# A change to a kernel

A Trainium2 kernel in raw Bass. Each change is traced through the code before it is run; then its result is given, and at the end why.

## The inputs

From the reference program:

~~~python
D_MODEL = 1024
BATCH = 1
SEQ = 256
DEPTH = 1
HEAD_DIM = 64
N_HEADS_A = 8
N_KV_A = 2
GQA_GROUP = N_HEADS_A // N_KV_A
N_HEADS_B = 8
WIDTH_A = N_HEADS_A * HEAD_DIM
WIDTH_B = N_HEADS_B * HEAD_DIM
KV_WIDTH_A = N_KV_A * HEAD_DIM
IN_WIDTH = WIDTH_A + 2 * KV_WIDTH_A + 3 * WIDTH_B
D_FF = 2816
CONV_WIDTH = 3
GRID_W = 64
ROPE_THETA = 10000.0
ROPE_AXIS_DIM = HEAD_DIM // 2
Q_BLOCK = 128
DIL_BLOCK = 64
DILATED_PATTERNS = ((128, 1), (512, 4), (2048, 16))
NORM_EPS = 1e-6
NEG_INF = -1e30
DEPTH_2 = 2
CTX_LEN = 256
ATT_HEADS = 8
ATT_HEAD_DIM = 64
ATT_QK_DIM = ATT_HEADS * 2 * ATT_HEAD_DIM
ATT_V_DIM = ATT_HEADS * 2 * ATT_HEAD_DIM
ROPE_BASE = 10000.0
ROPE_PAIRS = ATT_HEAD_DIM // 4
SSD_D_INNER = 2 * D_MODEL
SSD_HEAD_DIM = 64
SSD_HEADS = SSD_D_INNER // SSD_HEAD_DIM
SSD_GROUPS = 8
SSD_STATE = 128
SSD_CONV = 5
SSD_CHUNK = 128
SSD_CONV_DIM = SSD_D_INNER + 2 * SSD_GROUPS * SSD_STATE
D_FF_2 = 4 * D_MODEL
N_BRANCH = 2
N_MOD = 6
_drawn_inputs = setup_inputs
def setup_inputs(seed=0):
    out = dict(first_inputs(seed))
    for name, value in second_inputs(seed + 1).items():
        if name != "x":
            out[name + "_2"] = value
    return out
def setup_inputs(seed=0):
    import zlib
    import numpy as np
    out = dict(_drawn_inputs(seed))
    spreads = {}
    factors = {'conv_b': 4.52,
     'norm_mix_g_2': 4.553,
     'conv_b_2': 8.0,
     'ssd_d_2': 8.0,
     'ssd_norm_g_2': 7.683,
     'lambda_q1_2': 4.79,
     'lambda_k1_2': 8.0,
     'lambda_q2_2': 8.0,
     'lambda_k2_2': 8.0,
     'attn_subln_g_2': 8.0}
    for name, (base, spread) in spreads.items():
        noise = np.random.default_rng([zlib.crc32(name.encode()), seed]).standard_normal(out[name].shape)
        drawn = base * np.exp(spread * noise) if base else spread * noise
        out[name] = __import__('jax').numpy.asarray(drawn.astype(out[name].dtype))
    for name, factor in factors.items():
        out[name] = (out[name] * factor).astype(out[name].dtype)
    return out
~~~

## The kernel

This version passes the check below. Parts that the changes do not touch are left out, as marked.

~~~python
from contextlib import ExitStack, contextmanager
import numpy as np
import concourse.bass as bass
from concourse import mybir
F32 = mybir.dt.float32
F32R = mybir.dt.float32r
ALU = mybir.AluOpType
ACT = mybir.ActivationFunctionType
AX = mybir.AxisListType
P = 128
SEQ = 256
T = 2 * SEQ
D = 1024
KT = D // P
LT = SEQ // P
TT = T // P
HD = 64
HEADS = 8
D_FF = 2816
FFT = D_FF // P
# ... lines 21 to 23 left out
GROUPS = 8
GH = 4
GW = GH * HD
SSD_HEADS = 32
# ... lines 28 to 30 left out
N_MOD = 48
SLOTS = 4
SLAB = 2048
C_Z, C_X, C_B, C_C, C_DT, C_GA, C_GS = 3072, 5120, 7168, 8192, 9216, 9280, 10304
def shape_constants():
# ... lines 36 to 48 left out
    col = np.tile(np.arange(64, dtype=np.float32), 4)
# ... lines 50 to 57 left out
    cols = [ident, heads, ones, turn(16), turn(32),
            (i > j), (i < j), (i <= j), (i >= j),
            np.cos(ang1), np.sin(ang1), np.cos(ang2), np.sin(ang2)]
# ... lines 61 to 66 left out
class Counts:
    def __init__(self, eng):
        self.eng, self.n, self.i, self.per = eng, {}, None, {}
    def skip(self, sem, k=1):
        self.n[sem.name] = self.n.get(sem.name, 0) + k
# ... lines 72 to 76 left out
    def made(self, sem, k=1):
        self.skip(sem, k)
        return sem, k
    def need(self, sem, k=1):
        self.skip(sem, k)
        return sem, self.value(sem)
    def sofar(self, sem):
        return sem, self.value(sem)
# ... lines 85 to 96 left out
def two_blocks(nc, a, const, out):
    with ExitStack() as ctx:
# ... lines 99 to 102 left out
        PS = ctx.enter_context(nc.psum_tensor("PS", [P, 8, 512], F32))
# ... lines 104 to 106 left out
        with ExitStack() as plain:
# ... lines 108 to 112 left out
            xT = work("xT", KT, T)
            hT = work("hT", KT, T)
# ... lines 115 to 120 left out
        R = ctx.enter_context(nc.sbuf_tensor("rounded", [P, n_work], F32R))
# ... lines 122 to 137 left out
        rows, pieces = {}, []
# ... lines 139 to 162 left out
        V = sb("V", [P, n_rows])
        def col(name, j=0):
            return V[:, rows[name] + j:rows[name] + j + 1]
# ... lines 166 to 175 left out
        mod = sb("mod", [P, N_MOD, 2])
        mod_in = sb("mod_in", [P, N_MOD, 2])
        ctanh_b = sb("ctanh_b", [P, T])
        amix = sb("amix", [P, KT, 2])
        amlp = sb("amlp", [P, KT, 2])
        hgate = sb("hgate", [P, KT, 2])
        eps = sb("eps", [P, 1])
        spare = sb("spare", [P, 1])
        stat = sb("stat", [P, 256])
        by_head = sb("by_head", [P, TT, 7 * SSD_HEADS])
        dt, dta, wst = (by_head[:, :, n * 64:(n + 1) * 64] for n in range(3))
# ... lines 187 to 193 stand in the diff
        slot_loaded = [sem(f"slot_loaded{s}") for s in range(SLOTS)]
        mod_ready = sem("mod_ready")
        mod_copied = sem("mod_copied")
        mod_turned = sem("mod_turned")
# ... lines 198 to 200 left out
        dve_freed = sem("dve_freed")
        turned = sem("turned")
        turned_freed = sem("turned_freed")
        fence = sem("fence")
# ... lines 205 to 212 stand in the diff
            sem, ("head_sq", "head_ms", "head_rms", "head_normed", "rot_ready", "rot_done"))
        s_ready, max_ready, p_ready, a_ready, t_ready, at_ready, o_ready, o_done = map(
            sem, ("s_ready", "max_ready", "p_ready", "a_ready", "t_ready", "at_ready", "o_ready", "o_done"))
        y_summed, tok_rms, tok_scaled = map(sem, ("y_summed", "tok_rms", "tok_scaled"))
        conv_mid, taps_done, gate_act = map(sem, ("conv_mid", "taps_done", "gate_act"))
        dt_abs, dt_exp, dt_one, dt_ln, dta_ready, dec_ready, dec_exp = map(
            sem, ("dt_abs", "dt_exp", "dt_one", "dt_ln", "dta_ready", "dec_ready", "dec_exp"))
        conv_tanh, chan_ready, z_tanh = map(sem, ("conv_tanh", "chan_ready", "z_tanh"))
# ... lines 221 to 227 left out
        hi_ready = sem("hi_ready")
        lo_ready = sem("lo_ready")
# ... lines 230 to 232 left out
        relu_ready, squared = map(sem, ("relu_ready", "squared"))
        gated, out_ready, stored = map(sem, ("gated", "out_ready", "stored"))
# ... lines 235 to 241 left out
        def aside(buf, cols):
# ... lines 243 to 275 left out
        mix_at = [slabs_at("big2"), [AT["mid_a"] + SLAB, AT["big1"] + SLAB] + slabs_at("big2")]
        first_q = [slabs_at("mid_v"), [AT["mid_a"] + SLAB, AT["mid_a"]]]
        gate_at = [slabs_at("big2"), slabs_at("big2") + [AT["big1"] + 2 * SLAB, AT["big1"] + 3 * SLAB]]
        mlp_at = [slabs_at("mid_o"), slabs_at("mid_a") + [AT["mid_o"] + SLAB, AT["mid_o"]]]
        first_mlp = [[AT["big1"] + 2 * SLAB, AT["big1"] + 3 * SLAB], mlp_at[1][0:2]]
        out_sq = [view(big1, 0, KT, T), view(mid_v, SLAB, KT, SEQ)]
        h_hi, h_lo = view(R, AT["mid_o"], KT, T), view(R, AT["big2"] + KT * T, KT, T)
# ... lines 283 to 294 left out
        hm_hi = [view(R, AT["mid_v"], KT, T), view(R, AT["mid_v"], KT, SEQ)]
        hm_lo = view(R, AT["hT"], KT, T)
# ... lines 297 to 338 left out
        def _(sp):
# ... lines 340 to 355 left out
            def freed(slab):
# ... lines 357 to 412 left out
            halves = FFT // 2
# ... lines 414 to 417 left out
            for l in range(LAYERS):
# ... lines 419 to 430 left out
                after = [1, 2, 4, per_group]
# ... lines 432 to 444 left out
                with sp.Fori(1, GROUPS) as g:
                    for q in range(4):
                        s = (s0 + q) % SLOTS
                        sp.wait_ge(tile_ready, g * per_group + (total[0] + after[q] - per_group))
                        for dst, src in group_parts(s, q, g):
                            sp.dma_start(dst, src).then_inc(slot_loaded[s], 16)
# ... lines 451 to 479 left out
        def _(pe):
# ... lines 481 to 533 left out
            def split_weights(hi_at, lo_at, kt, width, k, place=None):
                s, n = slab[0] % SLOTS, splits[0]
                hi_at = hi_at if place is None else [place]
                slab[0] += 1
                splits[0] += 1
                c.skip(slot_loaded[s], k)
# ... lines 540 to 546 stand in the diff
                def work(j, i):
                    if rest:
                        w_hi, w_lo = split_weights(hi_at, lo_at, kt, width, 16 * loads)
                        passes = [(w_hi, rhs), (w_hi, rest), (w_lo, rhs)]
                    else:
                        passes = [(slot(weights(16 * loads), kt, width), rhs)]
                    half = j % halves
                    for m in range(per_slab):
                        b = tile[0] % 4
                        if half == 0:
                            ring_wait(freed)
                        for k in range(kt):
                            for n_pass, (w, x) in enumerate(passes):
                                mm = pe.matmul(PS[:, b, 0:cols], w[:, k, m * P:(m + 1) * P], x(half * kt + k),
                                               start=(half == 0 and k == 0 and n_pass == 0),
                                               stop=(half == halves - 1 and k == kt - 1 and n_pass == len(passes) - 1))
                        if half == halves - 1:
                            mm.then_inc(*c.made(tile_ready))
                            tile[0] += 1
# ... lines 566 to 573 stand in the diff
                        row_ready()
                        for m, b in enumerate(banks):
                            if k == 0 and m % 2 == 0:
                                parts.append(split_weights(hi_at, lo_at, kt, width, 16 * loads, first_at[m // 2]))
                            w_hi, w_lo = parts[m // 2]
                            for n_pass, (w, x) in enumerate(((w_hi, rhs), (w_hi, rest), (w_lo, rhs))):
                                mm = pe.matmul(PS[:, b, 0:cols], w[:, k, m % 2 * P:(m % 2 + 1) * P], x(k),
# ... lines 581 to 590 stand in the diff
                s0 = slab[0]
                assert body % SLOTS == 0 or n // body < 2
                per = [(slot_loaded[(s0 + q) % SLOTS], 16 * loads * len(range(q, body, SLOTS))) for q in range(SLOTS)]
                per += [(tile_ready, moved), (freed, moved)]
                bodies(n, body, work, per + [(split_ready, body)] * (rest is not None))
                ring_end(freed)
            def to_tokens(n, width, n_tok, freed, parts=None, hi_at=None, after=None):
                ring_begin(freed)
                def work(j, i):
# ... lines 600 to 604 left out
                    for t in range(n_tok):
                        b = tile[0] % 4
                        ring_wait(freed)
# ... lines 608 to 619 left out
            def mean_square(k, sq, cols):
                pe.wait_ge(*c.need(squares))
                mm = pe.matmul(PS[:, 4, 0:cols], ones, sq[:, k, 0:cols], start=(k == 0), stop=(k == KT - 1))
                if k == KT - 1:
                    mm.then_inc(*c.made(mean_sq))
            def one_behind(sq, cols, halves=1):
                def after(n):
# ... lines 627 to 630 left out
            def rows(n=1):
                return lambda: pe.wait_ge(*c.need(lo_ready, n))
# ... lines 633 to 657 left out
            pe.wait_ge(*c.need(scaled, KT))
# ... lines 659 to 737 left out
            turn_begin()
            for f in range(KT):
                turn([o1[:, t, f * P:(f + 1) * P] for t in range(LT)])
            turn_end()
# ... lines 742 to 755 stand in the diff
                in_parts = dict(rest=lambda k: h_lo[:, k, 0:q_cols], hi_at=mix_at[l])
                hi = lambda k: h_hi[:, k, 0:q_cols]
                to_features(4, hi, q_cols, act_freed, row_ready=rows(), first_at=first_q[l], **in_parts)
                to_features(4, lambda k: h_hi[:, k, :], T, act_freed, rest=lambda k: h_lo[:, k, :], hi_at=mix_at[l])
# ... lines 760 to 823 left out
                to_features(4, lambda k: att_hi[l][:, k, :], q_cols, dve_freed, rest=lambda k: att_lo[l][:, k, :],
                            hi_at=mix_at[l], after=decay_sums)
# ... lines 826 to 831 left out
                pe.wait_ge(*c.need(lo_ready, KT))
                def product(n, parts=range(2)):
# ... lines 834 to 836 left out
                    if parts[0] == 0:
# ... lines 838 to 840 left out
                        if freed_before[n]:
                            pe.wait_ge(*c.need(dve_freed, freed_before[n]))
# ... lines 843 to 951 left out
                pe.wait_ge(*c.need(dve_freed, 3))
# ... lines 953 to 962 left out
                to_features(4, lambda k: hs_hi[:, k, 0:q_cols], q_cols, act_freed, rest=lambda k: hs_lo[:, k, 0:q_cols],
                            hi_at=gate_at[l])
                to_features(KT, lambda k: y_hi[l][:, k, :], q_cols, dve_freed, kt=YT, width=P,
                            rest=lambda k: y_lo(l, k), hi_at=gate_at[l])
                pe.wait_ge(*c.need(lo_ready, KT))
                c.skip(gated, KT)
                to_features(4, lambda k: merged_hi[l][:, k, :], q_cols, dve_freed, rest=lambda k: merged_lo[l][:, k, :],
# ... lines 970 to 976 stand in the diff
                if l == 0:
                    for half in range(2):
                        to_features(HIDT // 4, h_of, T, lo_ready, **h_parts, **(first_row if half == 0 else {}))
                        to_features(KT, hid_of, T, dve_freed, kt=YT, width=P, body=KT, **hid_parts,
                                    after=one_behind(hT, T) if half else None)
                else:
                    to_features(HIDT // 2, h_of, SEQ, lo_ready, **h_parts, **first_row)
                    to_features(2 * KT, hid_of, SEQ, dve_freed, kt=YT, width=P, halves=2, body=2 * KT, **hid_parts,
                                after=one_behind(hT, SEQ, 2))
            mean_square(KT - 1, hT, SEQ)
            turn_begin()
            for b in range(2):
                pe.wait_ge(*c.need(scaled, 4))
# ... lines 990 to 992 left out
        def _(act):
# ... lines 994 to 1006 left out
            def norm(cols):
                for k in range(KT):
                    act.activation(hT[:, k, 0:cols], xT[:, k, 0:cols], ACT.Square).then_inc(*c.made(squares))
# ... lines 1010 to 1016 stand in the diff
                if k == KT - 2:
                    act.activation(spare[:, 0:1], eps[:, 0:1], ACT.Sqrt)
                act.activation(sq[:, k, 0:cols], xT[:, k, 0:cols], ACT.Square).then_inc(*c.made(squares))
            def round_first(slabs, n, at):
                act.wait_ge(*slab_loaded[slabs[n]])
                act.activation(view(R, at[n], SLAB), ring[:, slabs[n] % SLOTS, :], ACT.Copy).then_inc(*c.made(round_ready))
            def unload(dst, cols, func=ACT.Copy, scale=1.0):
# ... lines 1024 to 1026 left out
                act.activation(dst, PS[:, b:b + 1, 0:cols], func, scale=scale).then_inc(*c.made(act_freed))
# ... lines 1028 to 1034 left out
            def round_slab(slabs, n, at, size=SLAB):
                if n >= len(slabs):
                    return
                act.wait_ge(*slab_loaded[slabs[n]])
                if n >= len(at):
                    act.wait_ge(*slab_used[slabs[n - len(at)]])
                round_part(n, at, slabs[n], size)
# ... lines 1042 to 1044 left out
            def turned_to(dst, n, gain=None, freed=turned_freed):
# ... lines 1046 to 1048 left out
                if gain is None:
                    act.activation(dst, PS[:, b, 0:n], ACT.Copy).then_inc(*c.made(freed))
                else:
                    act.activation(dst, PS[:, b, 0:n], ACT.Copy, scale=gain).then_inc(*c.made(freed))
# ... lines 1053 to 1057 left out
            act.wait_ge(*c.sofar(turned_freed))
# ... lines 1059 to 1062 left out
            for e, name in enumerate(("c_2", "c_ctx_2")):
                act.activation(craw[:, :, e], V[:, rows[name]:rows[name] + KT], ACT.Copy).then_inc(*c.made(act_step))
            act.wait_ge(*c.sofar(act_step))
            act.activation(ctan[:, :, :], craw[:, :, :], ACT.Tanh, scale=0.5).then_inc(*c.made(cond_tanh))
# ... lines 1067 to 1069 left out
            def unload_head(j):
# ... lines 1071 to 1074 left out
                act.activation(raw1[:, j, :], PS[:, b, 0:SEQ], ACT.Copy).then_inc(*c.made(act_freed))
            def head_roots(n):
                act.wait_ge(*c.need(head_ms))
                act.activation(sq1[:, 2 * n:2 * n + 2, :], PS[:, 4 + n % 4, :].rearrange("p (a b) -> p a b", a=2), ACT.Sqrt,
                               scale=1.0 / HD, bias=eps[:, 0:1]).then_inc(*c.made(head_rms))
# ... lines 1080 to 1094 left out
            def exp1(u):
# ... lines 1096 to 1098 left out
                for e in range(2):
                    src = PS[:, 2 * (u % 2) + e, 0:SEQ] if UNITS1[u][0] == "A" else atmp[:, u % 2, e * SEQ:(e + 1) * SEQ]
                    ins = act.activation(prob[:, u % 2, e * SEQ:(e + 1) * SEQ], src, ACT.Exp,
                                         bias=stat[:, 2 * u + e:2 * u + e + 1], accum_out=stat[:, 64 + 2 * u + e:65 + 2 * u + e])
                    if e:
                        ins.then_inc(*c.made(p_ready))
            def weightsT(u, n):
# ... lines 1106 to 1108 left out
                act.activation(amatT[:, u % 2, 0:n], PS[:, 6, 0:n], ACT.Copy).then_inc(*c.made(at_ready))
# ... lines 1110 to 1118 left out
            for t in range(LT):
                for e in range(2):
                    act.activation(junk[:, 0:512], o1[:, t, e * 512:(e + 1) * 512], ACT.Square,
                                   accum_out=stat[:, 128 + 2 * t + e:129 + 2 * t + e]).then_inc(*c.made(act_step))
                    act.wait_ge(*c.sofar(act_step))
# ... lines 1124 to 1131 left out
            for k in range(KT):
                square_of_tile(k, hT, SEQ)
                if k in (3, 5):
                    round_slab(ups, k // 2 - 1, up_at)
# ... lines 1136 to 1142 stand in the diff
            def taps(j):
                for e in range(2):
                    b = (tile0 + 2 * j + e) % 4
                    act.wait_ge(*c.need(tile_ready))
                    act.activation(cv1[:, j % 2, e, :], PS[:, b, 0:SEQ], ACT.Identity, scale=col("conv_w", 44 + 22 * e + j),
                                   bias=col("conv_b", 22 * e + j)).then_inc(*c.made(conv_mid))
                round_slab(ups, 3 + j, up_at)
# ... lines 1150 to 1157 left out
            for n in range(len(downs)):
                round_slab(downs, n, down_at, down_words)
                if n >= 5 and n % 2:
                    square_of_tile((n - 5) // 2, hT, T)
            passed(KT)
            for l in range(LAYERS):
                halves = 2 if l == 0 else 1
                q_cols = halves * SEQ
                ny = len(y_chunks(l))
# ... lines 1167 to 1186 stand in the diff
                    with c.loop(4, [(tile_ready, 4), (act_freed, 4)]) as i:
                        for t in range(TT):
# ... lines 1189 to 1196 stand in the diff
                            round_slab(slabs, 3 + j // 2, mix_at[l])
                    for j in range(KT):
                        unload(kT[:, j:j + 1, :], T)
                        if j % 2:
                            round_slab(slabs, 7 + j // 2, mix_at[l])
# ... lines 1202 to 1208 left out
                act.dma_start(aside(x_aside, q_cols), xT[:, :, 0:q_cols]).then_inc(*c.made(put_aside, 16))
                units = units2(l)
                def exp2(u):
# ... lines 1212 to 1216 left out
                    for e in range(2):
                        act.activation(prob[:, u % 2, e * T:e * T + nk], PS[:, 2 * (u % 2) + e, 0:nk], ACT.Exp,
                                       bias=stat[:, 2 * u + e:2 * u + e + 1],
                                       accum_out=stat[:, 64 + 2 * u + e:65 + 2 * u + e]).then_inc(*c.made(p_ready))
                def sum_squares(u):
                    h, t = units[u]
                    act.wait_ge(*c.need(o_done))
                    act.wait_ge(*c.sofar(act_step))
# ... lines 1225 to 1234 left out
                act.wait_ge(*c.sofar(act_step))
                c.skip(a_ready, 2)
                c.skip(o_ready, 2)
                act.activation(stat[:, 224:224 + ny * HEADS], stat[:, 192:192 + ny * HEADS], ACT.Sqrt, scale=1.0 / P,
                               bias=eps[:, 0:1]).then_inc(*c.made(tok_rms))
# ... lines 1240 to 1248 left out
                def round_of_group(g, q):
# ... lines 1250 to 1252 left out
                    act.activation(view(R, group_hi(s, q), words), ring[:, s, 0:words], ACT.Copy).then_inc(*c.made(round_ready))
                act.wait_ge(*c.need(dt_abs))
                act.activation(dtx[1][:, :, :], dtx[0][:, :, :], ACT.Abs).then_inc(*c.made(act_step))
                act.wait_ge(*c.sofar(act_step))
                act.activation(dtx[2][:, :, :], dtx[1][:, :, :], ACT.Exp, scale=-1.0).then_inc(*c.made(dt_exp))
                for k in range(KT // 2):
                    act.activation(hs_hi[:, k, :], hT[:, k, :], ACT.Copy).then_inc(*c.made(hi_ready))
                act.wait_ge(*c.need(dt_one))
                act.activation(dtx[4][:, :, :], dtx[3][:, :, :], ACT.Ln).then_inc(*c.made(dt_ln))
                for k in range(KT // 2, KT):
                    act.activation(hs_hi[:, k, :], hT[:, k, :], ACT.Copy).then_inc(*c.made(hi_ready))
                act.wait_ge(*c.sofar(put_aside))
                for q in range(2):
                    round_of_group(0, q)
                for t in range(TT):
# ... lines 1268 to 1272 left out
                    if t == 0:
                        act.wait_ge(*c.need(dve_freed, KT // 2))
                        act.dma_start(aside(merged_aside, q_cols)[:, 0:KT // 2, :], merged[l][:, 0:KT // 2, :])\
                            .then_inc(*c.made(half_aside[0], 16))
                act.wait_ge(*c.need(dve_freed, KT // 2))
# ... lines 1278 to 1287 left out
                def middle(g, p, j):
# ... lines 1289 to 1291 left out
                    act.activation(chans[l][p][:, j, 0:cols], PS[:, j % 3, 0:cols], ACT.Identity, scale=V[:, bass.ds(g * st + (cw + 64 + off), 1)],
                                   bias=V[:, bass.ds(g * st + (cb + off), 1)]).then_inc(*c.made(conv_mid))
# ... lines 1294 to 1300 left out
                def gate_of_z(p, b):
                    act.wait_ge(*c.need(tile_ready))
                    act.activation(sz[p][:, 2 * b:2 * b + 2, :], PS[:, (4 + b) % 3, :].rearrange("p (t n) -> p t n", t=2), ACT.Tanh,
                                   scale=0.5).then_inc(*c.made(z_tanh))
# ... lines 1305 to 1321 left out
                def squares_of(g):
                    for t in range(ny):
                        act.wait_ge(*c.need(y_done))
                        act.wait_ge(*c.sofar(act_step))
                        act.activation(squares_out, yg[:, t, bass.ds(g * GW, GW)], ACT.Square,
                                       accum_out=stat[:, bass.ds(g + (128 + t * GROUPS), 1)]).then_inc(*c.made(act_step))
                def turn_of(g, p, last=None, products=True, first=False):
                    after = products and g + 1 < GROUPS
# ... lines 1330 to 1359 left out
                act.wait_ge(*c.sofar(half_aside[0]))
# ... lines 1361 to 1368 left out
                act.wait_ge(*c.sofar(half_aside[1]))
# ... lines 1370 to 1379 left out
                act.dma_start(xT[:, :, 0:q_cols], aside(x_aside, q_cols)).then_inc(*c.made(taken_back, 16))
# ... lines 1381 to 1398 left out
                act.dma_start(back[l], aside(merged_aside, q_cols)).then_inc(*c.made(taken_back, 16))
                passed(KT)
                for k in range(KT):
# ... lines 1402 to 1404 left out
                    act.activation(merged_hi[l][:, k, :], back[l][:, k, :], ACT.Copy).then_inc(*c.made(hi_ready))
# ... lines 1406 to 1408 left out
                c.skip(dve_freed, KT)
                s0 = first_slab["mlp", l]
                slabs = range(s0, s0 + HIDT)
                for k in range(KT):
                    square_of_tile(k, out_sq[l], q_cols)
# ... lines 1414 to 1425 stand in the diff
                    tile[0] += 1
                    act.wait_ge(*c.need(relu_ready))
                    act.activation(PS[:, b, 0:q_cols], PS[:, b, 0:q_cols], ACT.Square).then_inc(*c.made(squared))
                    act.wait_ge(*c.sofar(squared))
                    act.activation(hid_hi[l][:, n:n + 1, :], PS[:, b:b + 1, 0:q_cols], ACT.Copy).then_inc(*c.made(hi_ready))
# ... lines 1431 to 1459 left out
            for b in range(2):
                for t in range(LT):
# ... lines 1462 to 1464 left out
                    act.activation(res[:, t, 512 * b:512 * (b + 1)], PS[:, bk, :], ACT.Copy).then_inc(*c.made(out_ready))
# ... lines 1466 to 1468 left out
        def _(dve):
# ... lines 1470 to 1475 left out
            def settle(sem=None):
                dve.wait_ge(*c.sofar(sem or dve_step))
            def step(ins):
                return ins.then_inc(*c.made(dve_step))
            def bc(ap, n, axis=2):
                return ap.unsqueeze(2).broadcast_to([P, ap.shape[1], n])
            def bc_mid(ap, n):
# ... lines 1483 to 1497 stand in the diff
                c.skip(tile_ready, n)
                tile[0] += n
            def next_tile():
# ... lines 1501 to 1505 left out
            def rest_of_turned(lo, hi, gain, n):
                b = 4 + bank4[0] % 4
                bank4[0] += 1
                dve.wait_ge(*c.need(hi_ready))
                dve.scalar_tensor_tensor(out=lo, in0=PS[:, b, 0:n], scalar=gain, in1=hi, op0=ALU.mult, op1=ALU.subtract)\
                    .then_inc(*c.made(turned_freed))
            def rest_of(lo, x, hi):
                dve.wait_ge(*c.need(hi_ready))
                dve.tensor_tensor(lo, x, hi, ALU.subtract).then_inc(*c.made(lo_ready))
# ... lines 1515 to 1537 left out
            dve.memset(eps[:, :], EPS).then_inc(*c.made(vec_ready))
            dve.wait_ge(small_loaded, 16 * 9 * LAYERS)
            for l in range(LAYERS):
                for n in range(2):
# ... lines 1542 to 1544 left out
                    ins = dve.reduce_sum(lam_s[:, 2 * l + n:2 * l + n + 1], pr, AX.X)
                    if l == LAYERS - 1 and n == 1:
                        ins.then_inc(*c.made(lam_sum))
# ... lines 1548 to 1584 left out
            for n in range(3):
# ... lines 1586 to 1591 left out
                dve.tensor_tensor(src, src, t2, ALU.add).then_inc(*c.made(rot_done))
# ... lines 1593 to 1610 left out
            def weights1(u):
# ... lines 1612 to 1616 left out
                dst = amat[:, u % 2, :]
                rs = stat[:, 64 + 2 * u:66 + 2 * u]
                if kind == "A":
                    dve.reciprocal(stat[:, 160 + 2 * u:162 + 2 * u], rs).then_inc(*c.made(a_ready))
                else:
                    for e in range(2):
                        r = slice(e * SEQ, (e + 1) * SEQ)
                        ins = dve.scalar_tensor_tensor(out=dst[:, r], in0=src[:, r], scalar=1.0, in1=times_seen[q],
                                                       op0=ALU.mult, op1=ALU.mult, accum_out=rs[:, e:e + 1])
                        if e:
                            ins.then_inc(*c.made(a_ready))
# ... lines 1628 to 1653 left out
            for t in range(LT):
                for e in range(2):
                    h = o1[:, t, e * 512:(e + 1) * 512]
                    dve.tensor_scalar(h, h, stat[:, 144 + 2 * t + e:145 + 2 * t + e], None, ALU.mult).then_inc(*c.made(tok_scaled))
# ... lines 1658 to 1664 stand in the diff
                    b = (tile0 + 2 * j + e) % 4
                    dve.wait_ge(*c.need(conv_mid))
                    c.skip(tile_ready)
                    cv = cv1[:, j % 2, e, :]
                    step(dve.scalar_tensor_tensor(out=cv[:, 1:SEQ], in0=PS[:, b, 0:SEQ - 1], scalar=col("conv_w", 22 * e + j),
                                                  in1=cv[:, 1:SEQ], op0=ALU.mult, op1=ALU.add))
                    settle()
                    dve.scalar_tensor_tensor(out=cv[:, 0:SEQ - 1], in0=PS[:, b, 1:SEQ], scalar=col("conv_w", 88 + 22 * e + j),
                                             in1=cv[:, 0:SEQ - 1], op0=ALU.mult, op1=ALU.add).then_inc(*c.made(taps_done))
# ... lines 1674 to 1678 left out
                dve.tensor_tensor(PS[:, bv, 0:SEQ], PS[:, bg, 0:SEQ], cv1[:, j % 2, 1, :], ALU.mult).then_inc(*c.made(dve_freed))
                settle()
                settle(dve_freed)
                dve.tensor_tensor(ffn_lo[:, n, :], PS[:, bv:bv + 1, 0:SEQ], ffn_hi[:, n, :], ALU.subtract)\
                    .then_inc(*c.made(dve_freed))
            tile[0] += 2 * FFT
            def mods_of_mix(l):
                part_of_mods(l, 0, 2 * EARLY)
                gain_of_norm(l, amix, 8, "norm_mix_g_2")
                dve.tensor_scalar(hgate[:, :, :], mod[:, 16:24, :], 0.5, None, ALU.mult).then_inc(*c.made(mods_ready))
                settle(mods_ready)
            mods_of_mix(0)
            for k in range(KT):
                b = next_tile()
                dve.tensor_tensor(xT[:, k, 0:SEQ], xT[:, k, 0:SEQ], PS[:, b, 0:SEQ], ALU.add).then_inc(*c.made(dve_freed))
            for l in range(LAYERS):
# ... lines 1695 to 1701 stand in the diff
                    dve.wait_ge(*c.need(rot_ready))
                    if n >= 2:
                        settle(rot_done)
                    step(dve.tensor_tensor(rot2[:, n % 2, :], PS[:, 4 + n % 4, 0:SEQ], sin2, ALU.mult))
                    step(dve.tensor_tensor(h, h, cos2, ALU.mult))
                    settle()
                    dve.tensor_tensor(h, h, rot2[:, n % 2, :], ALU.add).then_inc(*c.made(rot_done))
# ... lines 1709 to 1717 left out
                def weights2(u):
# ... lines 1719 to 1728 left out
                    dve.scalar_tensor_tensor(out=amat[:, u % 2, 0:nk], in0=prob[:, u % 2, T:T + nk], scalar=r1,
                                             in1=prob[:, u % 2, 0:nk], op0=ALU.mult, op1=ALU.add).then_inc(*c.made(a_ready))
# ... lines 1731 to 1759 left out
                for t in range(TT):
                    b = next_tile()
                    dve.tensor_tensor(dtx[0][:, t, :], PS[:, b, 0:64], head_in[:, l, 0:64], ALU.add).then_inc(*c.made(dve_freed))
# ... lines 1763 to 1767 left out
                dve.tensor_scalar(dtx[3][:, :, :], dtx[2][:, :, :], 1.0, None, ALU.add).then_inc(*c.made(dt_one))
# ... lines 1769 to 1784 left out
                def merge(n):
                    b = next_tile()
                    h = merged[l][:, n:n + 1, :]
                    dve.scalar_tensor_tensor(out=h, in0=h, scalar=1.0, in1=PS[:, b:b + 1, 0:q_cols], op0=ALU.add,
                                             op1=ALU.mult).then_inc(*c.made(dve_freed))
# ... lines 1790 to 1805 left out
                def taps(g, p, j):
# ... lines 1807 to 1812 left out
                    for n, d in enumerate((-2, -1, 1, 2)):
                        to, fr = slice(max(0, -d), SEQ - max(0, d)), slice(max(0, d), SEQ - max(0, -d))
                        ins = dve.scalar_tensor_tensor(out=cv[:, :, to], in0=u[:, :, fr],
# ... lines 1816 to 1849 left out
                def starts(g):
# ... lines 1851 to 1854 left out
                    for n in range(1, 3):
# ... lines 1856 to 1860 left out
                        for d in range(2):
                            h = hin[:, 3 * d + n, :]
                            ins = dve.tensor_tensor(h, h, st[3 * d + n], ALU.add)
# ... lines 1864 to 1944 left out
                for k in range(KT):
# ... lines 1946 to 1948 left out
                    dve.scalar_tensor_tensor(out=g, in0=g, scalar=1.0, in1=PS[:, b, 0:q_cols], op0=ALU.add, op1=ALU.mult)\
                        .then_inc(*c.made(dve_freed))
                    settle(dve_freed)
                    dve.tensor_tensor(m, m, g, ALU.add).then_inc(*c.made(gated))
# ... lines 1953 to 1955 left out
                def add_gated(gate_of):
                    for k in range(KT):
                        b = next_tile()
                        for e in range(halves):
                            r = slice(e * SEQ, (e + 1) * SEQ)
                            ins = dve.scalar_tensor_tensor(out=xT[:, k, r], in0=PS[:, b, r], scalar=gate_of(k, e), in1=xT[:, k, r],
                                                           op0=ALU.mult, op1=ALU.add)
                            if e == halves - 1:
                                ins.then_inc(*c.made(dve_freed))
                add_gated(lambda k, e: hgate[:, k, e:e + 1])
                def rest_of_mlp(k):
# ... lines 1967 to 1973 stand in the diff
                def relu_of():
                    b = next_tile()
                    h = PS[:, b, 0:q_cols]
                    dve.tensor_scalar(h, h, 0.0, None, ALU.max).then_inc(*c.made(relu_ready))
                    return b
                def rest_of_hidden(n, b):
                    dve.wait_ge(*c.need(hi_ready))
                    dve.tensor_tensor(hid_lo[l][:, n, :], PS[:, b, 0:q_cols], hid_hi[l][:, n, :], ALU.subtract)\
                        .then_inc(*c.made(lo_ready))
# ... lines 1983 to 2002 left out
        def _(pool):
# ... lines 2004 to 2021 left out
            split_slabs = []
            def in_pieces(n):
                return [slice(k, min(k + 512, n)) for k in range(0, n, 512)]
            def rest_in_place(s, hi_at, lo_at, size):
                raw, hi, lo = ring[:, s, :], view(R, hi_at, size), view(R, lo_at, size)
                for r in in_pieces(size):
                    ins = pool.tensor_tensor(lo[:, r], raw[:, r], hi[:, r], ALU.subtract)
                ins.then_inc(*c.made(split_ready))
# ... lines 2030 to 2036 left out
            def split(slabs, hi_at):
                def one(q, i, slope, free_slope):
                    s, n = slabs[q] % SLOTS, len(split_slabs)
                    loaded, at = slab_loaded[slabs[q]]
                    pool.wait_ge(loaded, i * slope + at)
                    if n >= 2:
                        freed, at = slab_used[split_slabs[n - 2]]
                        pool.wait_ge(freed, i * free_slope + at)
                    raw, hi = ring[:, s, :], view(R, hi_at[n % 2], SLAB)
                    for r in in_pieces(SLAB):
                        ins = pool.tensor_tensor(hi[:, r], raw[:, r], ones[:, 0:1].broadcast_to([P, 512]), ALU.mult)
                    ins.then_inc(*c.made(pool_step))
                    pool.wait_ge(*c.sofar(pool_step))
                    rest_in_place(s, hi_at[n % 2], AT["ring"] + s * SLAB, SLAB)
                    split_slabs.append(slabs[q])
                body, turns = min(4, len(slabs)), len(slabs) // 4
                for q in range(body):
                    one(q, 0, 0, 0)
                if turns >= 2:
                    moved = [(slab_loaded[slabs[q + body]][1] - slab_loaded[slabs[q]][1],
                              slab_used[slabs[q + body]][1] - slab_used[slabs[q]][1]) for q in range(body)]
                    with c.loop(turns - 1, [(pool_step, body), (split_ready, body)]) as i:
                        for q in range(body):
                            one(body + q, i, *moved[q])
                    split_slabs.extend(slabs[2 * body:])
            def first_rests(slabs, at):
                for n, hi_at in enumerate(at):
                    pool.wait_ge(*c.need(round_ready))
                    rest_in_place(slabs[n] % SLOTS, hi_at, AT["ring"] + slabs[n] % SLOTS * SLAB, SLAB)
            stage()
            rests(up_slabs, up_at, body=FFT, lo_at=(FFT // 2) * up_rest_at)
            rests(range(first_slab["down"], first_slab["down"] + 2 * KT), down_at, size=FFT // 2 * P)
            c.skip(o_done, len(UNITS1))
            for l in range(LAYERS):
# ... lines 2071 to 2079 stand in the diff
                    pool.wait_ge(*c.need(o_done, len(units2(l))))
                    a0 = first_slab["attn_o", l]
                    split(range(a0, a0 + 4), mix_at[l])
                else:
                    s0 = first_slab["q", l]
                    first_rests(range(s0, s0 + 4), first_q[l] + mix_at[l][2:4])
# ... lines 2086 to 2099 left out
                def group(g, first=False):
                    nxt, after = g + 1 < GROUPS, g + 2 < GROUPS
# ... lines 2102 to 2104 left out
                    pool.wait_ge(*c.sofar(pool_step))
# ... lines 2106 to 2148 left out
                    pool.wait_ge(*c.sofar(xd_ready))
# ... lines 2150 to 2154 left out
                if l == 0:
                    s0 = first_slab["gs", l]
                    split(range(s0, s0 + 4), gate_at[l])
                    split(range(s0 + 4, s0 + 4 + KT), gate_at[l])
                    split(range(s0 + 4 + KT, s0 + 8 + KT), gate_at[l])
                else:
                    s0 = first_slab["gs", l]
# ... lines 2162 to 2170 stand in the diff
                else:
                    s0 = first_slab["mlp", l]
                    rests(range(s0, s0 + HIDT), mlp_at[l])
_INS = [
    "x", "norm1_g", "w_in", "qa_norm_g", "ka_norm_g", "qb_norm_g", "kb_norm_g", "outa_norm_g", "outb_norm_g",
    "w_out", "norm2_g", "w_up", "conv_w", "conv_b", "w_down", "c_2", "ctx_2", "c_ctx_2", "ada_w_2", "ada_b_2",
# ... lines 2177 to 2197 left out
~~~

## The check

Each version is built for the chip and then run in the instruction-level simulator with its race detector on. The run must end, and the outputs must be finite and agree with the reference within bounds. A version can fail by a data race, a semaphore race, a deadlock, NaN or inf, wrong values, a read of memory that it has not written, or a refusal by the build. The simulator fills memory that was never written with NaN and refuses most reads of bytes that still belong to an earlier tile. The race detector takes semaphore waits and drains, with what follows from them, as order. Queue order serves between TensorE's matmuls and transposes, except in the row-tile case below; on another engine it does not order a compute instruction's write after an earlier compute instruction's read, whatever the distance. It also counts as data races, when nothing orders them, two engines on one PSUM bank and 32-partition quadrant, reads included; two matmuls from different row tiles of one tiling mode into one bank and quadrant; and two Pool instructions in which different Q7 cores both read or both write the same 16 partitions, the cores being counted from each operand's start partition. A wait on an engine's compute instruction covers its earlier compute instructions. Most reads of SBUF or PSUM bytes last written under another tensor's name are refused, padding included.

## Change 1, to the kernel above

~~~diff
--- before.py
+++ after.py
@@ -187,7 +187,6 @@
         of_group = sb("of_group", [P, TT, 7, GH])
         edec = sb("edec", [P, TT, 192])
         rms = ctanh_b[:, :]
-        rstd = by_head[:, :, :].rearrange("p t n -> p (t n)")[:, 0:T]
         xin = view(mid_o, 0, TT, D)
         const_loaded, tables_loaded, x_loaded, vec_loaded, small_loaded = map(
             sem, ("const_loaded", "tables_loaded", "x_loaded", "vec_loaded", "small_loaded"))
@@ -205,8 +204,7 @@
         act_step = sem("act_step")
         dve_step = sem("dve_step")
         pool_step = sem("pool_step")
-        squares, mean_sq, rms_ready, scaled, shifted = map(
-            sem, ("squares", "mean_sq", "rms_ready", "scaled", "shifted"))
+        squares, mean_sq, rms_ready, scaled = map(sem, ("squares", "mean_sq", "rms_ready", "scaled"))
         vec_ready, lam_sum, lam_exp, cond_tanh, cond_ready, mods_ready = map(
             sem, ("vec_ready", "lam_sum", "lam_exp", "cond_tanh", "cond_ready", "mods_ready"))
         head_sq, head_ms, head_rms, head_normed, rot_ready, rot_done = map(
@@ -540,7 +538,7 @@
                 pe.wait_ge(*c.need(split_ready))
                 return part_of_slab(hi_at, n, kt, width), part_of_slab(lo_at, n, kt, width) if lo_at else lo_slab(s, kt, width)
             def to_features(n, rhs, cols, freed, kt=KT, width=256, halves=1, loads=1, body=None,
-                            rest=None, hi_at=None, lo_at=None, after=None, row_ready=None, first_at=(None, None)):
+                            rest=None, hi_at=None, lo_at=None, after=None, row_ready=None, first_at=(None, None), aside=4):
                 ring_begin(freed)
                 per_slab = width // P
                 body = body or SLOTS * halves
@@ -566,8 +564,8 @@
                         if after:
                             after(j * per_slab + m)
                 def side_by_side():
-                    banks = [(tile[0] + m) % 4 for m in range(4)]
-                    for m in range(4):
+                    banks = [(tile[0] + m) % 4 for m in range(aside)]
+                    for m in range(aside):
                         ring_wait(freed)
                     parts = []
                     for k in range(kt):
@@ -581,10 +579,10 @@
                                                start=(k == 0 and n_pass == 0), stop=(k == kt - 1 and n_pass == 2))
                             if k == kt - 1:
                                 mm.then_inc(*c.made(tile_ready))
-                    tile[0] += 4
+                    tile[0] += aside
                 if row_ready:
                     side_by_side()
-                    for j in range(2, 4):
+                    for j in range(aside // 2, 4):
                         work(j, 0)
                     n -= 4
                 moved = body * per_slab // halves
@@ -742,14 +740,13 @@
             to_features(4, lambda k: mix1[:, k, :], SEQ, dve_freed, after=one_behind(hT, SEQ))
             mean_square(KT - 1, hT, SEQ)
             c.skip(scaled, KT)
-            to_features(FFT, lambda k: hm_hi[1][:, k, :], SEQ, dve_freed, loads=2, body=FFT, row_ready=rows(),
+            to_features(FFT, lambda k: hm_hi[1][:, k, :], SEQ, dve_freed, loads=2, body=FFT, row_ready=rows(), aside=2,
                         rest=lambda k: hm_lo[:, k, 0:SEQ], hi_at=up_at, lo_at=up_rest_at)
             splits[0] = 0
             to_features(2 * KT, lambda k: ffn_hi[:, k, :], SEQ, dve_freed, kt=FFT // 2, width=P, halves=2, body=2 * KT,
                         rest=lambda k: ffn_lo[:, k, :], hi_at=down_at, after=one_behind(hT, T, 2))
             for l in range(LAYERS):
                 mean_square(KT - 1, hT, T)
-                c.skip(shifted, 2 * KT)
                 c.skip(scaled, 2 * KT)
                 n_half = 2 if l == 0 else 1
                 q_cols = n_half * SEQ
@@ -970,7 +967,7 @@
                             hi_at=gate_at[l], after=one_behind(out_sq[l], q_cols))
                 mean_square(KT - 1, out_sq[l], q_cols)
                 c.skip(scaled, n_half * KT)
-                first_row = dict(row_ready=rows(n_half), first_at=first_mlp[l])
+                first_row = dict(row_ready=rows(n_half), first_at=first_mlp[l], aside=4 if l == 0 else 2)
                 h_parts = dict(rest=lambda k: hm_lo[:, k, 0:q_cols], hi_at=mlp_at[l])
                 hid_parts = dict(rest=lambda k: hid_lo[l][:, k, :], hi_at=mlp_at[l])
                 h_of, hid_of = lambda k: hm_hi[l][:, k, :], lambda k: hid_hi[l][:, k, :]
@@ -1010,7 +1007,7 @@
                 root(cols)
             def root(cols):
                 act.wait_ge(*c.need(mean_sq))
-                act.activation(rms[:, 0:cols], PS[:, 4, 0:cols], ACT.Sqrt, scale=1.0 / D, bias=eps[:, 0:1])\
+                act.activation(PS[:, 4, 0:cols], PS[:, 4, 0:cols], ACT.Sqrt, scale=1.0 / D, bias=eps[:, 0:1])\
                     .then_inc(*c.made(rms_ready))
             def square_of_tile(k, sq, cols):
                 act.wait_ge(*c.need(dve_freed))
@@ -1136,7 +1133,7 @@
             root(SEQ)
             for k in range(KT):
                 act.wait_ge(*c.need(scaled))
-                act.activation(hm_hi[1][:, k, :], hT[:, k, 0:SEQ], ACT.Copy).then_inc(*c.made(hi_ready))
+                act.activation(hm_hi[1][:, k, :], PS[:, 5 + k % 3, 0:SEQ], ACT.Copy).then_inc(*c.made(hi_ready))
             round_slab(ups, 2, up_at)
             c.skip(lo_ready, KT)
             tile0 = tile[0]
@@ -1167,20 +1164,31 @@
                 s0 = first_slab["q", l]
                 a0 = first_slab["attn_o", l]
                 slabs = [*range(s0, s0 + 16), *range(a0, a0 + 4)]
-                for k in range(6 if l == 0 else 0, KT):
-                    if k == KT - 1:
-                        round_first(slabs, 0, first_q[l])
-                    square_of_tile(k, hT, T)
-                root(T)
-                round_first(slabs, 1, first_q[l])
+                if l == 0:
+                    square_of_tile(6, hT, T)
+                    round_first(slabs, 0, first_q[l])
+                    square_of_tile(7, hT, T)
+                    root(T)
+                    round_first(slabs, 1, first_q[l])
+                else:
+                    for k in range(KT):
+                        if k >= KT - 2:
+                            round_first(slabs, k - KT + 2, first_q[l])
+                        square_of_tile(k, hT, T)
+                    root(T)
+                    round_slab(slabs, 2, mix_at[l])
                 act.wait_ge(*c.need(mods_ready))
                 for k in range(KT):
-                    for e in range(2):
+                    halves_of = [slice(e * SEQ, (e + 1) * SEQ) for e in range(2)]
+                    for e, r in enumerate(halves_of):
                         act.wait_ge(*c.need(scaled))
-                        h = hT[:, k, e * SEQ:(e + 1) * SEQ]
-                        act.activation(h, h, ACT.Identity, bias=mod[:, k, e:e + 1]).then_inc(*c.made(shifted))
-                    act.wait_ge(*c.sofar(shifted))
-                    act.activation(h_hi[:, k, :], hT[:, k, :], ACT.Copy).then_inc(*c.made(hi_ready))
+                        act.activation(hT[:, k, r], PS[:, 5 + k % 3, r], ACT.Identity, bias=mod[:, k, e:e + 1])
+                    for e, r in enumerate(halves_of):
+                        ins = act.activation(h_hi[:, k, r], PS[:, 5 + k % 3, r], ACT.Identity, bias=mod[:, k, e:e + 1])
+                    ins.then_inc(*c.made(hi_ready))
+                    if l == 0 and k == 3:
+                        round_first(slabs, 2, [None, None, *mix_at[l]])
+                round_first(slabs, 3, [None, None, *mix_at[l]] if l == 0 else mix_at[l])
                 if l == 0:
                     unloads(KT, lambda j: qT[l][:, bass.ds(j, 1), :], T, scale=HD ** -0.5)
                     unloads(KT, lambda j: kT[:, bass.ds(j, 1), :], T)
@@ -1189,8 +1197,6 @@
                             unload(v2[:, t:t + 1, bass.ds(i * 256, 256)], 256)
                     unloads(KT, lambda j: merged[l][:, bass.ds(j, 1), :], T, ACT.Tanh, 0.5)
                 else:
-                    for n in range(2, 4):
-                        round_slab(slabs, n, mix_at[l])
                     for j in range(KT):
                         unload(qT[l][:, j:j + 1, :], SEQ, scale=HD ** -0.5)
                         if j % 2 and j > 1:
@@ -1414,12 +1420,16 @@
                     if k in (3, 5):
                         round_first(slabs, k // 2 - 1, first_mlp[l])
                 root(q_cols)
+                if l == 0:
+                    round_first(slabs, 2, [None, None, *mlp_at[l]])
                 for k in range(KT):
                     for e in range(halves):
                         r = slice(e * SEQ, (e + 1) * SEQ)
                         act.wait_ge(*c.need(scaled))
-                        act.activation(hm_hi[l][:, k, r], hT[:, k, r], ACT.Identity, bias=mod[:, 24 + k, e:e + 1])\
+                        act.activation(hm_hi[l][:, k, r], PS[:, 5 + k % 3, r], ACT.Identity, bias=mod[:, 24 + k, e:e + 1])\
                             .then_inc(*c.made(hi_ready))
+                    if l == 0 and k == 3:
+                        round_first(slabs, 3, [None, None, *mlp_at[l]])
                 c.skip(lo_ready, 3 * KT + halves * KT)
                 def square(n):
                     b = tile[0] % 4
@@ -1483,15 +1493,21 @@
                 return ap.unsqueeze(1).broadcast_to([P, n, ap.shape[1]])
             def norm(gain, cols, rest=None):
                 dve.wait_ge(*c.need(rms_ready))
-                step(dve.reciprocal(rstd[:, 0:cols], rms[:, 0:cols]))
+                rstd = PS[:, 4, :]
+                step(dve.reciprocal(rstd[:, 0:cols], rstd[:, 0:cols]))
                 settle()
+                taken = []
                 for k in range(KT):
+                    if rest and k >= 3:
+                        dve.wait_ge(*taken[k - 3])
                     for e in range(-(-cols // SEQ)):
                         r = slice(e * SEQ, (e + 1) * SEQ)
-                        dve.scalar_tensor_tensor(out=hT[:, k, r], in0=xT[:, k, r], scalar=gain(k, e), in1=rstd[:, r],
+                        dst = PS[:, 5 + k % 3, r] if rest else hT[:, k, r]
+                        dve.scalar_tensor_tensor(out=dst, in0=xT[:, k, r], scalar=gain(k, e), in1=rstd[:, r],
                                                  op0=ALU.mult, op1=ALU.mult).then_inc(*c.made(scaled))
                     if rest and k:
                         rest(k - 1)
+                        taken.append(c.sofar(lo_ready))
                 if rest:
                     rest(KT - 1)
             def passed(n):
@@ -1658,7 +1674,8 @@
             for k in range(KT):
                 b = next_tile()
                 dve.tensor_tensor(xT[:, k, 0:SEQ], xT[:, k, 0:SEQ], PS[:, b, 0:SEQ], ALU.add).then_inc(*c.made(dve_freed))
-            norm(lambda k, e: col("norm2_g", k), SEQ, lambda k: rest_of(hm_lo[:, k, 0:SEQ], hT[:, k, 0:SEQ], hm_hi[1][:, k, :]))
+            norm(lambda k, e: col("norm2_g", k), SEQ,
+                 lambda k: rest_of(hm_lo[:, k, 0:SEQ], PS[:, 5 + k % 3, 0:SEQ], hm_hi[1][:, k, :]))
             tile0 = tile[0]
             for j in range(FFT):
                 for e in range(2):
@@ -1695,7 +1712,14 @@
                 halves = 2 if l == 0 else 1
                 q_cols = halves * SEQ
                 ny = len(y_chunks(l))
-                norm(lambda k, e: amix[:, k, e:e + 1], T, lambda k: rest_of(h_lo[:, k, :], hT[:, k, :], h_hi[:, k, :]))
+                def rest_of_mix(k):
+                    dve.wait_ge(*c.need(hi_ready))
+                    for e in range(2):
+                        r = slice(e * SEQ, (e + 1) * SEQ)
+                        ins = dve.scalar_tensor_tensor(out=h_lo[:, k, r], in0=PS[:, 5 + k % 3, r], scalar=mod[:, k, e:e + 1],
+                                                       in1=h_hi[:, k, r], op0=ALU.add, op1=ALU.subtract)
+                    ins.then_inc(*c.made(lo_ready))
+                norm(lambda k, e: amix[:, k, e:e + 1], T, rest_of_mix)
                 passed(8 + 8)
                 for n in range(2 * KT):
                     h = (qT[l] if n < KT else kT)[:, n % KT, 0:SEQ]
@@ -1967,7 +1991,7 @@
                     for e in range(halves):
                         r = slice(e * SEQ, (e + 1) * SEQ)
                         dve.wait_ge(*c.need(hi_ready))
-                        dve.scalar_tensor_tensor(out=hm_lo[:, k, r], in0=hT[:, k, r], scalar=mod[:, 24 + k, e:e + 1],
+                        dve.scalar_tensor_tensor(out=hm_lo[:, k, r], in0=PS[:, 5 + k % 3, r], scalar=mod[:, 24 + k, e:e + 1],
                                                  in1=hm_hi[l][:, k, r], op0=ALU.add, op1=ALU.subtract)\
                             .then_inc(*c.made(lo_ready))
                 norm(lambda k, e: amlp[:, k, e:e + 1], q_cols, rest_of_mlp)
@@ -2071,9 +2095,8 @@
                 ny = len(y_chunks(l))
                 if l == 0:
                     s0 = first_slab["q", l]
-                    first_rests(range(s0, s0 + 2), first_q[l])
-                    split_slabs.extend([s0 - 1] * 2)
-                    split(range(s0 + 2, s0 + 4), mix_at[l])
+                    first_rests(range(s0, s0 + 4), first_q[l] + mix_at[l])
+                    split_slabs.extend([s0 - 1, s0 - 1, s0 + 2, s0 + 3])
                     split(range(s0 + 4, s0 + 8), mix_at[l])
                     split(range(s0 + 8, s0 + 12), mix_at[l])
                     split(range(s0 + 12, s0 + 16), mix_at[l])
@@ -2162,9 +2185,8 @@
                     rests(range(s0, s0 + 8 + KT), gate_at[l])
                 if l == 0:
                     s0 = first_slab["mlp", l]
-                    first_rests(range(s0, s0 + 2), first_mlp[l])
-                    split_slabs.extend([s0 - 1] * 2)
-                    split(range(s0 + 2, s0 + 4), mlp_at[l])
+                    first_rests(range(s0, s0 + 4), first_mlp[l] + mlp_at[l])
+                    split_slabs.extend([s0 - 1, s0 - 1, s0 + 2, s0 + 3])
                     split(range(s0 + 4, s0 + 8), mlp_at[l])
                     for n in range(1, 4):
                         split(range(s0 + 8 * n, s0 + 8 * n + 8), mlp_at[l])
~~~

### Trace

1. Hunks in diff order.
 - `rstd` over `by_head` is dropped, and so is semaphore `shifted`.
 - `to_features` gets `aside=4`. `side_by_side` uses `aside` banks, and `work` starts at `aside // 2`. The up projection and the layer-1 MLP pass `aside=2`.
 - PE drops `c.skip(shifted, 2 * KT)`.
 - `root` writes bank 4 in place instead of `rms`.
 - ACT reads PSUM banks `5 + k % 3` for `hm_hi[1]`, `hT`, `h_hi` and `hm_hi[l]`. Slabs 2 and 3 of q and mlp are rounded by ACT.
 - DVE `norm` takes its reciprocal in bank 4, and with `rest` writes banks 5..7, guarded by `taken`.
 - The three rests read PSUM.
 - Pool uses `first_rests` for four slabs, and `split_slabs` gets new entries.

2. `side_by_side` with `aside=2`: banks are `tile[0]` and `tile[0]+1` mod 4, with one part taken at m=0. One slab is consumed, `tile[0] += 2`, then `work` runs j=1,2,3. That is four slabs and eight tiles, the same total as 2 slabs plus j=2,3. `n -= 4` still matches. The slab and tile counts agree.

3. Operand legality. `dve.reciprocal` has bank 4 as its only input. The scaling instruction takes `in0=xT` from SBUF and `in1=rstd` from PSUM, with an fp32 output in PSUM. The rests take `in0` from PSUM and `in1` (`h_hi`, `hm_hi`) from SBUF. Never are two tensor inputs in PSUM, and the written elements are 4 bytes wide. Legal on each count.

4. Bank 4 order. PE's last `mean_square` makes `mean_sq`. ACT waits for it and writes the root in place, making `rms_ready`. DVE waits for that, writes the reciprocal, and `settle()` precedes the readers. In the norms with `rest`, ACT's next PSUM reads are in 5..7, and the printed feature matmuls use banks `tile % 4`, so 0..3. No second engine meets bank 4 here in the printed lines.

5. Are banks 5..7 reused too early across k? At k=3, DVE waits on `taken[0]`, appended after `rest(0)` at k=1, and writes bank 5. At k=4, `taken[1]` was appended at k=2 after `rest(1)`. At k=7, `taken[4]` covers `rest(4)`, the last user of bank 6. `rest(0)` itself waited for `hi_ready`, which follows ACT's reads of that bank (a wait on an ACT instruction covers its earlier ones). Reuse over three trips is closed by `dve.wait_ge(*taken[k - 3])`.

6. Two engines on neighbouring k: while ACT reads bank 5+k%3, DVE may write k+1 or read k-1, which are the other two banks. Disjoint.

7. Two engines within one k. First `cols=SEQ` (norm2): a single e, one `scaled`, and ACT reads after it. `rest_of` reads after `hi_ready`. No conflict there.

8. Within one k for the mix norm, `cols=T`, 512 columns. `-(-cols // SEQ)` is 2. `PS` is `[P, 8, 512]` F32, so `PS[:, 5, 0:256]` and `PS[:, 5, 256:512]` share one 2 KiB bank and all four quadrants. DVE at k=0 writes columns 0:256 and makes `scaled` (relative value 1), then writes 256:512 and makes value 2, with no wait between the two.
 - ACT runs `for e, r in enumerate(halves_of): act.wait_ge(*c.need(scaled))`, and at e=0 the needed value is 1. It may at once run `act.activation(hT[:, k, r], PS[:, 5 + k % 3, r], ...)` on columns 0:256 of bank 5.
 - Does anything order that read against DVE's second write? ACT waits for 2 only at e=1, after issuing the read. DVE waits for no ACT event before the e=1 write; its first `hi_ready` wait is in `rest(0)`, at k=1. Nothing orders them.
 - The columns are disjoint, but the Trainium skill's PSUM page states that two engines on one bank and quadrant collide even on disjoint columns. The check counts this too.

9. Does a middle trip differ? At k=4 `taken[1]` orders DVE against ACT's reads of k=1 only, and the half-0 read of k=4 against the half-1 write of k=4 is again free. At k=7 it is the same in bank 6. The previous kernel wrote `hT` in SBUF, where disjoint halves were harmless, so the one-half wait was sufficient there. Both layers run this norm at T, so all 16 trips carry the gap.

10. The layer-0 MLP norm has `halves=2` and repeats the pattern: `act.wait_ge(*c.need(scaled))` per e, then a read of `PS[:, 5 + k % 3, r]` beside DVE's e=1 write. In layer 1, `halves=1`, so it is absent.

11. Slabs 2 and 3 of q in layer 0. The old `split` waited on `slab_used[s0 - 1]` before overwriting `big2`; `round_first` waits only for loading. Is the region free? ACT has passed `root(T)`, which needs `mean_sq`, whose last matmul follows the down matmuls on PE in order. ACT's `hi_at` writes therefore come after those reads. The mlp slabs are likewise after `root(q_cols)`. `mix_at[0]` shifted by two `None`s gives index 2 and 3 the two `big2` places, matching Pool's `first_q[l] + mix_at[l]`. Four `split_slabs` entries keep the parity `n % 2`, and entries 2 and 3 supply the correct users.

12. Deadlock check on the mix: ACT at k=0 needs `scaled` 2, which DVE gives before its `hi_ready` wait in `rest(0)`. ACT then gives `hi_ready`, and DVE proceeds. `round_first(slabs, 2, ...)` after k=3 waits only for the load; SP's own waits are left out. No cycle is visible in printed lines.

13. Weighing: step 8 is a same-bank ACT read against a DVE write with no ordering path, present on every T-wide trip, first met at layer 0's mix norm. Step 10 repeats it later. No build refusal or hang was found ahead of it. The forecast is a PSUM bank conflict reported as a data race.

Verdict before the run: it fails with a data race (chance of passing: 5 in 100).

### Result

The version failed with a data race.

~~~text
PsumBankConflict: PSUM bank conflict (core 0): Activation READ(PS) and the earlier DVE WRITE(PS) both use PSUM bank 5, partitions 0-31, and nothing orders them: the earlier instruction is DVE instruction #359 and engine Activation is only synchronized with DVE instructions through #358.
Prior Instruction I-18187 : DVE TensorScalarPtr out=[dt.float32@PS_set+2816:[[4096, 128], [1, 256]]] in=[dt.float32@xT_set+256:[[4096, 128], [1, 256]], dt.float32@amix_set+1:[[16, 128], [1, 1]], dt.float32@PS_set+2304:[[4096, 128], [1, 256]]] op0=AluOpType.mult reverse0=False op1=AluOpType.mult reverse1=False apply_transpose=False is_tensor_scalar_addr=False is_scalar_tensor_tensor=True is_tensor_tensor_scan=False negate_second_output=False  update:S[scaled]++1
Current Instruction I-14838 : ACT Activation wait:S[scaled]>=17 out=[dt.float32@hT_set:[[4096, 128], [1, 256]]] in=[dt.float32@PS_set+2560:[[4096, 128], [1, 256]], dt.float32@mod_set:[[96, 128], [1, 1]], 1, 0] func=ActivationFunctionType.Identity 
~~~

## Trying a fix

Steps 8 and 10 found it: DVE #359 writes bank 5 columns 256:512 (`PS_set+2816`), while ACT, at `scaled>=17`, reads from 2560. ACT needs both halves first. `rest_of_mlp` has the mirrored slip: its first `hi_ready` leaves ACT's second read unordered.

~~~diff
--- before.py
+++ after.py
@@ -1181,6 +1181,6 @@
                 for k in range(KT):
                     halves_of = [slice(e * SEQ, (e + 1) * SEQ) for e in range(2)]
+                    act.wait_ge(*c.need(scaled, 2))
                     for e, r in enumerate(halves_of):
-                        act.wait_ge(*c.need(scaled))
                         act.activation(hT[:, k, r], PS[:, 5 + k % 3, r], ACT.Identity, bias=mod[:, k, e:e + 1])
                     for e, r in enumerate(halves_of):
@@ -1424,7 +1424,7 @@
                     round_first(slabs, 2, [None, None, *mlp_at[l]])
                 for k in range(KT):
+                    act.wait_ge(*c.need(scaled, halves))
                     for e in range(halves):
                         r = slice(e * SEQ, (e + 1) * SEQ)
-                        act.wait_ge(*c.need(scaled))
                         act.activation(hm_hi[l][:, k, r], PS[:, 5 + k % 3, r], ACT.Identity, bias=mod[:, 24 + k, e:e + 1])\
                             .then_inc(*c.made(hi_ready))
@@ -1989,7 +1989,7 @@
                 add_gated(lambda k, e: hgate[:, k, e:e + 1])
                 def rest_of_mlp(k):
+                    dve.wait_ge(*c.need(hi_ready, halves))
                     for e in range(halves):
                         r = slice(e * SEQ, (e + 1) * SEQ)
-                        dve.wait_ge(*c.need(hi_ready))
                         dve.scalar_tensor_tensor(out=hm_lo[:, k, r], in0=PS[:, 5 + k % 3, r], scalar=mod[:, 24 + k, e:e + 1],
                                                  in1=hm_hi[l][:, k, r], op0=ALU.add, op1=ALU.subtract)\
~~~

ACT now starts on a bank only after both DVE writes, and the MLP rest starts only after both ACT reads. The totals of `scaled` and `hi_ready` per row stay the same. DVE issues both writes before any wait on that row's `hi_ready`, so no cycle arises. The remaining risk is a second fault in the early rounding of slabs 2 and 3, whose regions and slot waits rest partly on left-out lines. Chance of passing: 85 in 100.

The patched version failed with a data race.

~~~text
RaceCondition: Single-core race (core 0)
WRITE(rounded) without proper synchronization with prior op READ(rounded) which is PE instruction #12031, but this WRITE is only synchronized with PE instructions through #12025.
Prior Instruction I-12990 :  PE Matmult out=[dt.float32@PS_set+512:[[4096, 128], [1, 256]]] in=[dt.float32r@rounded_set+32768:[[45056, 128], [1, 256]], dt.float32r@rounded_set+12416:[[45056, 128], [1, 128]]] start_tensor_calc=False stop_tensor_calc=False tile_size=(128, 128) tile_position=(0, 0) 
Current Instruction I-17153 : ACT Activation wait:S[scaled]>=65 out=[dt.float32r@rounded_set+32768:[[45056, 128], [1, 256]]] in=[dt.float32@PS_set+2560:[[4096, 128], [1, 256]], dt.float32@mod_set+48:[[96, 128], [1, 1]], 1, 0] func=ActivationFunctionType.Identity  update:S[hi_ready]++1
~~~

### A second try, on top of the first

The first fault is gone; the race that it hid now shows. ACT awaits `scaled>=65`: 8 + 8 + 16 + 16 + 16, plus 1, so layer 1's MLP norm at k=0, writing `hm_hi[1]`. ACT knows PE through #12025, likely the last `mean_square`. #12031 then is row 0's sixth matmul (two banks, three passes): PE read the row before it was written. This call alone passes `lo_ready` both as `freed` and in `rows`. Likely `ring_begin` sets that count back by four and each `ring_wait` returns one; `aside=2` returns two, so the row waits ask two too few. The MLP's `aside` argument set this off. A repair must make all four ring waits precede the rows. The up projection's ring uses `dve_freed`, so its `aside=2` may stay.

~~~diff
--- before.py
+++ after.py
@@ -968,5 +968,5 @@
                 mean_square(KT - 1, out_sq[l], q_cols)
                 c.skip(scaled, n_half * KT)
-                first_row = dict(row_ready=rows(n_half), first_at=first_mlp[l], aside=4 if l == 0 else 2)
+                first_row = dict(row_ready=rows(n_half), first_at=first_mlp[l])
                 h_parts = dict(rest=lambda k: hm_lo[:, k, 0:q_cols], hi_at=mlp_at[l])
                 hid_parts = dict(rest=lambda k: hid_lo[l][:, k, :], hi_at=mlp_at[l])
~~~

With the default of four, both MLP layers run four ring waits before the first row wait, as in the kernel that passed, and each row again waits for its own `lo_ready`. Slabs and tiles keep their totals, and `first_mlp[1]` holds the two places needed. The PSUM norm and early rounding stay. The remaining risk is a later fault in layer 1 or at the output that this race hid. Chance of passing: 87 in 100.

The patched version passed the check.

The run confirms that both races are gone in the simulator; the patched version was not run on a chip. It does not prove the `hi_ready` hunk alone, nor the four-count offset, a guess at the left-out `ring_begin` and `ring_wait`. "This call alone" is false: layer 0's `to_features(HIDT // 4, h_of, T, lo_ready, ...)` does the same in its first half. "A repair must make all four ring waits precede the rows" is too strong: row waits whose targets do not depend on how many ring waits came first should also order the rows, and `aside=2` could then stay. The patch cures both faults, but gives up `aside=2` in layer 1's MLP.

## Why change 1 failed

The deciding rule stands in the Trainium skill's PSUM page and in the first message: two engines may not use one bank and 32-partition quadrant unordered, even at disjoint columns. Before the change these halves were in `hT` in SBUF, where disjoint columns sufficed.

The second fault has its own rule: in `Counts.need` a wait's target is a running count, so moving waits on a semaphore behind other waits on it lowers the targets of those others. With `aside=2`, two of the four `ring_wait` calls moved behind the row waits, into `work`. Before the change all four `ring_wait` calls came ahead of the row waits, so the row waits on `lo_ready` had their full targets and protected the rows.

The first fault matters on the chip too: where the accesses coincide, the PSUM page gives a `PSUM_COLLISION` error and mostly wrong data for the reader, while a write that collided only with a read landed intact.

The trace in hindsight. The forecast was right. Step 8 decided it, and the message confirms its bank, engines and first trip. Step 10's fault is mended in the patched version; no run reported it by itself.

Step 10 missed another conflict in layer 0's MLP, the one in `rest_of_mlp`. Step 5's conclusion on reuse still holds there, because `rest_of_mlp` waits for both halves before its last `lo_ready`.

Step 2 compared only slabs and tiles, not the waits on `lo_ready`, which serves as `freed` and in `row_ready`. The second run showed the race that follows in layer 1's MLP. That the row waits fell two short remains likely, since `ring_wait` is left out.

To carry over. When a tile handed over in halves moves from SBUF to PSUM, check that each engine's accesses to that bank and quadrant are ordered against the other engine's accesses to every half there, reads included. When the number or the order of counted waits on a semaphore changes, recount the targets of the waits on it that follow.
